# A change to a kernel

A Trainium2 kernel in raw Bass. Each change is traced through the code before it is run; then its result is given, and at the end why.

## The inputs

From the reference program:

~~~python
D_MODEL = 1024
BATCH = 1
SEQ = 512
DEPTH = 2
DEC_BATCH = 1
DEC_SEQ = 32
PAST_LEN = 1024
CHUNK = 64
Q_BLOCK = 128
N_MEM = 256
EPS = 1e-6
NEG_BIG = -1e30
EXP_CLIP = 80.0
FOX_HEADS = 8
FOX_DIM = 64
FOX_BIAS_INIT = 2.0
MLA_HEADS = 4
MLA_Q_RANK = 384
MLA_KV_RANK = 256
MLA_NOPE = 128
MLA_ROPE = 64
MLA_V = 128
ROPE_THETA = 10000.0
HG_HEADS = 4
HG_DK = 128
HG_DV = 128
X_HEADS = 4
X_DIM = 128
D_FF = 4 * D_MODEL
N_BRANCH = 3
BRANCH_W = 512
IN_SIZES = (FOX_HEADS * FOX_DIM, FOX_HEADS * FOX_DIM, FOX_HEADS * FOX_DIM, FOX_HEADS,
            MLA_Q_RANK, MLA_KV_RANK, MLA_ROPE,
            HG_HEADS * HG_DK, HG_HEADS * HG_DK, HG_HEADS * HG_DV, HG_HEADS * HG_DV,
            D_MODEL, D_MODEL, D_MODEL)
D_IN = sum(IN_SIZES)
kernel_name = 'hybrid_streaming_encoder_step'
~~~

The reference program's inputs, by name, type and shape:

~~~text
x_prompt: float32 [1, 512, 1024]
x_sample: float32 [1, 32, 1024]
cache_fox_k: float32 [2, 1, 1024, 8, 64]
cache_fox_v: float32 [2, 1, 1024, 8, 64]
cache_fox_logf: float32 [2, 1, 1024, 8]
cache_mla_ckv: float32 [2, 1, 1024, 256]
cache_mla_kpe: float32 [2, 1, 1024, 64]
state_hgrn: float32 [2, 1, 4, 128, 128]
cache_mem_k: float32 [2, 1, 256, 4, 128]
cache_mem_v: float32 [2, 1, 256, 4, 128]
mem_prompt: float32 [1, 256, 1024]
w_in: float32 [2, 1024, 7368]
b_fox: float32 [2, 8]
g_mla_q: float32 [2, 384]
w_mla_uq: float32 [2, 384, 768]
g_mla_kv: float32 [2, 256]
w_mla_ukv: float32 [2, 256, 1024]
g_hgrn_out: float32 [2, 128]
lb_hgrn: float32 [2, 512]
w_branch: float32 [2, 3, 512, 1024]
w_out: float32 [2, 1024, 1024]
w_xq: float32 [2, 1024, 512]
w_mem_k: float32 [2, 1024, 512]
w_mem_v: float32 [2, 1024, 512]
w_xo: float32 [2, 512, 1024]
w_up: float32 [2, 1024, 4096]
w_down: float32 [2, 4096, 1024]
g_norm: float32 [2, 6, 1024]
~~~

## The kernel

This version passes the check below. Parts that the changes do not touch are left out, as marked.

~~~python
from contextlib import ExitStack
import numpy as np
import concourse.bass as bass
from concourse import mybir
F32 = mybir.dt.float32
F32R = mybir.dt.float32r
U8 = mybir.dt.uint8
ALU = mybir.AluOpType
ACT = mybir.ActivationFunctionType
AX = mybir.AxisListType
P = 128
D_MODEL, SEQ, DEPTH, DEC_SEQ, PAST_LEN = 1024, 512, 2, 32, 1024
CHUNK, N_MEM, EPS, NEG_BIG, EXP_CLIP = 64, 256, 1e-6, -1e30, 80.0
FOX_HEADS, FOX_DIM = 8, 64
MLA_HEADS, MLA_Q_RANK, MLA_KV_RANK, MLA_NOPE, MLA_ROPE, MLA_V = 4, 384, 256, 128, 64, 128
ROPE_THETA = 10000.0
HG_HEADS, HG_DIM = 4, 128
X_HEADS, X_DIM = 4, 128
D_FF = 4 * D_MODEL
NT = SEQ + DEC_SEQ
HALF = NT // 2
TB = SEQ // P
KT = D_MODEL // P
# ... lines 24 to 29 left out
MLP_GROUPS = D_FF // D_MODEL
# ... lines 31 to 37 left out
K_ID, K_ONES, K_CAUSAL, K_CHUNK, K_SAMPLE, K_ROT = 0, 128, 256, 384, 512, 544
K_COS, K_SIN, K_RESET, K_SEL = 672, 672 + NT, 672 + 2 * NT, 672 + 3 * NT
K_HEAD = K_SEL + 256
K_END = K_HEAD + FOX_HEADS
# ... lines 42 to 47 stand in the diff
class Turns:
    def __init__(self):
        self.fills, self.uses, self.of, self.layer = {}, {}, {}, None
    def add(self, bank, name, parts=1):
# ... lines 52 to 66 left out
def weight_slots():
# ... lines 68 to 86 left out
    w_in(C_HF, 4, "hf"), w_in(C_HG, 4, "hg"), w_in(C_HQ, 4, "hq"), w_in(C_HI, 4, "hi")
# ... lines 88 to 94 left out
    for g in range(MLP_GROUPS):
# ... lines 96 to 115 left out
def plan_layer(t, count, layer):
    t.layer = layer
    def gemm(*names):
        for n in names:
            if n in THIRDS:
                t.add(THIRDS[n][0], (n, 0)), t.add(THIRDS[n][1], (n, 1))
                continue
            t.add(f"G{count['g'] % 2}", n)
            count["g"] += 1
# ... lines 125 to 130 left out
        for tb in range(TB + 1):
# ... lines 132 to 160 left out
    def branch(b, memory=False):
        for j in range(KT // 2):
# ... lines 163 to 166 left out
            for i in MEMORY_AT.get((b, j), ()):
                gemm(memory_name(i))
    stat(0)
    gemm(*[("fq", n) for n in range(4)], *[("fk", n) for n in range(4)], ("ff", 0), *[("fv", n) for n in range(4)])
    tokens("fk")
    for tb in range(TB + 1):
# ... lines 173 to 176 left out
    for g in range(2):
# ... lines 178 to 180 left out
        if g == 0:
            gemm(*[("foxs", 1, "KT", j) for j in range(4)])
# ... lines 183 to 188 left out
    gemm(*[("cq", n) for n in range(QT)])
    gemm(("ckv", 0))
    stat(1)
    gemm(*[("ckv", n) for n in range(1, MT)], ("kpe", 0))
# ... lines 193 to 195 left out
    gemm(*[("qn", h) for h in range(4)], ("qpe", 0), ("qpe", 1))
# ... lines 197 to 201 left out
    for h in range(4):
        gemm(("kn", h))
    for tb in range(TB):
        gemm(("vm", tb))
# ... lines 206 to 209 left out
    branch(1)
    gemm(*[(k, n) for k in ("hf", "hg", "hq", "hi") for n in range(4)])
    gate("hi"), gate("hi 2")
# ... lines 213 to 220 stand in the diff
                tr(("hg", "O", h - 1)), tr(("hg", "Os", h - 1))
            if h < HG_HEADS and lv in HG_GATE_AT:
                a = HG_GATE_AT.index(lv)
                t.add(("A0", "A1")[a], (("gate", 2, HG_GATE + h), a))
        if h < HG_HEADS:
            tr(("hg", "kdT", h)), tr(("hg", "kdTs", h))
        if h == HG_HEADS - 1:
            gate("kd")
    gate("hg")
    gemm(*[("hg", "feat", f) for f in range(4)])
    branch(2, memory=True)
    for n in range(KT):
        gemm(("out", n), *[memory_name(i) for i in MEMORY_AT.get(("out", n), ())])
# ... lines 234 to 238 left out
    gemm(*[("xq", n) for n in range(4)])
# ... lines 240 to 242 left out
    gemm(*[("xo", n) for n in range(KT)])
    stat(5)
    stat(6)
    for g in range(MLP_GROUPS):
        gemm(*[("up", g, n) for n in range(KT)])
        if g == MLP_GROUPS - 1 and layer + 1 < DEPTH:
            tr(("vec",))
        gemm(*[("down", g, n) for n in range(KT)])
# ... lines 251 to 264 left out
def hybrid_encoder(nc, A, O):
    with ExitStack() as ctx:
# ... lines 267 to 284 left out
        masks = sb("level_masks", [P, NL, P], U8)
# ... lines 286 to 292 left out
        acc_rs = sb("square_sum_and_rs", [P, 2, NT])
        acc, rs, PT = acc_rs[:, 0, :], acc_rs[:, 1, :], acc_rs
        eg = sb("gate_exp", [P, 2, NT])
# ... lines 296 to 303 left out
        R = alternatives(
# ... lines 305 to 314 left out
            [("hgap0", [P, 2176], F32), ("ho_tok", [P, TB, 512], F32), ("hsq", [P, HG_DIM], F32),
             ("hST", [P, TB, P], F32), ("hAT", [P, 2, TB, P], F32),
             ("hATs", [DEC_SEQ, 2, DEC_SEQ], F32), ("hkdT", [P, TB, P], F32), ("hkdTs", [DEC_SEQ, P], F32),
             ("hS0", [P, HG_HEADS, P], F32), ("hSf", [P, HG_HEADS, P], F32),
# ... lines 319 to 322 left out
        S = alternatives(
# ... lines 324 to 329 left out
            [("ckv", [P, MT, NT], F32), ("wukv", [P, MT, 1024], F32),
             ("qn", [P, 4, NT], F32), ("qpe", [P, 2, NT], F32), ("kn", [P, 4, SEQ], F32),
# ... lines 332 to 340 left out
            [("hq", [P, 4, NT], F32), ("hf", [P, 4, NT], F32), ("hk", [P, 4, NT], F32), ("hg", [P, 4, NT], F32),
             ("hv", [P, TB, 512], F32), ("hv_s", [DEC_SEQ, 512], F32), ("ho_s", [DEC_SEQ, 512], F32),
             ("hE", [P, 2, NT], F32)],
# ... lines 344 to 358 left out
        BANK = {"G0": psum[:, 0:2, :], "G1": psum[:, 2:4, :], "A0": psum[:, 4, :], "A1": psum[:, 5, :],
                "T": psum[:, 6, :], "O": psum[:, 7, :]}
        SCORES = psum[:, 4:7, :].rearrange("p a b -> p (a b)")
        ident, ones = cst[:, K_ID:K_ID + P], cst[:, K_ONES:K_ONES + P]
# ... lines 363 to 368 stand in the diff
        high_split, weights_split = sem("high_split"), sem("weights_split")
        vector_chain, scalar_chain = sem("vector_chain"), sem("scalar_chain")
        square_ready, square_sum_ready, rs_ready = sem("square_ready"), sem("square_sum_ready"), sem("rs_ready")
# ... lines 372 to 376 left out
        hl_diff, hl_exp, hl_scaled = sem("hl_diff"), sem("hl_exp"), sem("hl_scaled")
        hd_diff, hd_exp, hd_scaled = sem("hd_diff"), sem("hd_exp"), sem("hd_scaled")
        zeros_ready = sem("zeros_ready")
        sigmoid_ready = sem("sigmoid_ready")
        r_hi_ready, r_lo_ready = sem("r_hi_ready"), sem("r_lo_ready")
# ... lines 382 to 393 left out
        PER_LAYER = [
            (square_ready, sum(NORMS)), (square_sum_ready, len(NORMS) - len(PE_SUMS)), (rs_ready, len(NORMS)),
            (h32_ready, KT), (h_hi_ready, H_PARTS), (h_lo_ready, H_PARTS), (x_ready, 3 * KT),
            (cqn_ready, 1), (rope_ready, 3), (row_max, 68), (sample_probs, 4), (o_hi_ready, 19),
# ... lines 398 to 404 stand in the diff
            (DMA["out"], 32), (DMA["x_out"], 16), (DMA["x_back"], 16)]
        def since(s, n):
            return n + layer_now[0] * next(per for of, per in PER_LAYER if of is s)
# ... lines 408 to 410 left out
        def filled(eng, name, part=None, l=None):
            bank, fills, _, parts = turn(name, l)
            eng.wait_ge(FILLED[bank], fills + (parts if part is None else part))
# ... lines 414 to 416 left out
        def bank_free(pe, name):
            bank, _, uses, _ = turn(name)
            if uses:
                pe.wait_ge(EMPTIED[bank], uses)
            return BANK[bank]
        def bank_of(name):
            return BANK[turn(name)[0]]
        def one_bank(bank):
            return bank[:, 0, :] if len(bank.shape) == 3 else bank
        def fill_sem(name):
            return FILLED[turn(name)[0]]
# ... lines 428 to 431 left out
        def pieces(name):
            if name in THIRDS:
                return [((name, a), bank_of((name, a))[:, 0:HALF], slice(a * HALF, (a + 1) * HALF)) for a in range(2)]
# ... lines 435 to 441 left out
        def g_tile(name, rows=P):
            return bank_of(name)[0:rows, :, 0:HALF]
# ... lines 444 to 521 left out
                                    w_hi[:, at % SPLIT, :].bitcast(F32), ALU.subtract).then_inc(weights_split, 1)
        def level_view(tile, lv):
            w = 2 * LEVELS[lv]
            return tile[:, 0:SEQ if w > DEC_SEQ else NT].rearrange("p (b w) -> p b w", w=w)
# ... lines 526 to 532 stand in the diff
            emptied(pool, ("br", 1, KT - 1)), emptied(pool, ("br", 1, KT - 2))
            nc.gpsimd.memset(R["hAT"][:, :, :, :], 0.0).then_inc(zeros_ready, 1)
# ... lines 535 to 544 stand in the diff
        def pool_layer(pool, l):
            for s in range(N_SLOTS):
                if not SLOT_OF["gate", 2, HG_GATE] <= s < SLOT_OF["gate", 2, HG_GATE + HG_HEADS]:
                    split_slot(pool, l, s)
# ... lines 549 to 558 left out
        def gemm(pe, name, hi, lo, cols=(0, NT), wait_h=None, wait_r=None):
            G = bank_free(pe, name)
            whi, wlo = slot_weights(pe, name)
            kt = whi.shape[1]
            n = cols[1] - cols[0]
            parts = [(0, HALF), (HALF, NT)] if n == NT else [cols]
            order = [(k, a) for a in range(len(parts)) for k in range(kt)]
            if wait_h is not None or wait_r is not None:
                order = [(k, a) for k in range(kt) for a in range(len(parts))]
            for k, a in order:
                c0, c1 = parts[a]
                if a == 0 and wait_h is not None:
                    pe.wait_ge(h_lo_ready, since(h_lo_ready, wait_h + k + 1))
                if a == 0 and wait_r is not None:
                    pe.wait_ge(r_lo_ready, since(r_lo_ready, wait_r + k + 1))
                dst = G[:, a, 0:c1 - c0]
                pe.matmul(dst, whi[:, k, :], hi[:, k, c0:c1], start=k == 0, stop=False)
                pe.matmul(dst, whi[:, k, :], lo[:, k, c0:c1], start=False, stop=False)
                last = pe.matmul(dst, wlo[:, k, :], hi[:, k, c0:c1], start=False, stop=k == kt - 1)
            last.then_inc(fill_sem(name), 1)
        SQUARES = {0: S["sqx"], 4: sq, 6: sq}
        def square_tile(pe, k, t):
            pe.wait_ge(square_ready, since(square_ready, SQ0[k] + t + 1))
            for a in range(2):
                name = ("stat", k, a)
                dst = bank_free(pe, name) if t == 0 else bank_of(name)
                last = pe.matmul(dst[:, 0:HALF], ones, SQUARES[k][:, t, a * HALF:(a + 1) * HALF],
                                 start=t == 0, stop=t == KT - 1)
                if t == KT - 1:
                    last.then_inc(fill_sem(name), 1)
        def norm_products(pe, k, names, hi, lo, base):
            banks, split = [], []
            for name in names:
                banks.append(bank_free(pe, name))
                split.append(slot_weights(pe, name))
            for t in range(KT):
                pe.wait_ge(h_lo_ready, since(h_lo_ready, base + t + 1))
                for name, G, (whi, wlo) in zip(names, banks, split):
# ... lines 597 to 602 left out
                    if t == KT - 1:
                        last.then_inc(fill_sem(name), 1)
# ... lines 605 to 608 left out
        def half_product(pe, name, a, hi, lo):
# ... lines 610 to 616 left out
            last.then_inc(fill_sem((name, a)), 1)
# ... lines 618 to 623 left out
        def stat(pe, k):
            pe.wait_ge(square_sum_ready, since(square_sum_ready, k + 1 - sum(j < k for j in PE_SUMS)))
            for a in range(2):
                dst = bank_free(pe, ("stat", k, a))
                pe.matmul(dst[:, 0:HALF], ones, acc[:, a * HALF:(a + 1) * HALF], start=True, stop=True) \
                    .then_inc(fill_sem(("stat", k, a)), 1)
        def transposes(pe, name, pieces):
# ... lines 631 to 634 left out
            last.then_inc(fill_sem(name), 1)
# ... lines 636 to 638 left out
        def tokens(pe, kind, tiles):
            for tb in range(TB + 1):
# ... lines 641 to 647 left out
                last.then_inc(fill_sem((kind, "tok", tb)), 1)
        def attention(pe, kind, scores, values, dv, prepare):
            units = prompt_units(HEADS[kind])
            for i in range(len(units) + 3):
                if i < len(units):
                    qb, h = units[i]
                    dst = bank_free(pe, (kind, "S", i))[:, 0:keys(kind, qb)]
                    scores(pe, qb, h, dst).then_inc(fill_sem((kind, "S", i)), 1)
# ... lines 656 to 660 left out
                if i >= 3:
# ... lines 662 to 670 left out
                    last.then_inc(fill_sem(name), 1)
# ... lines 672 to 674 left out
        def sample_transposes(pe, kind, n_keys):
            Ps, _ = SBUF_P[kind]
            pe.wait_ge(sample_probs, since(sample_probs, SPROB[kind]))
            for j, b0 in enumerate(range(0, n_keys, 512)):
# ... lines 679 to 683 left out
                last.then_inc(fill_sem((kind, "PT", j)), 1)
# ... lines 685 to 701 left out
        def branch(pe, b):
            if b < 2:
                emptied(pe, (("fox", "mla")[b], "feat", 3))
            for n in range(0, KT, 2):
                gemm(pe, ("br", b, n), r_hi, r_lo, wait_r=0 if (b, n) == (2, 0) else None)
# ... lines 707 to 715 left out
        def pe_fox(pe):
# ... lines 717 to 722 left out
            gemm(pe, ("ff", 0), h_hi, h_lo, wait_h=H0)
# ... lines 724 to 728 left out
            for tb in range(TB + 1):
                c0, c1 = (P * tb, P * tb + P) if tb < TB else (SEQ, NT)
                name = ("flogf", tb)
                pe.matmul(bank_free(pe, name)[0:c1 - c0, 0:FOX_HEADS], S["flogT"][:, c0:c1],
                          ident[0:FOX_HEADS, 0:FOX_HEADS], start=True, stop=True).then_inc(fill_sem(name), 1)
# ... lines 734 to 736 left out
            for j in range(2):
# ... lines 738 to 742 left out
                last.then_inc(fill_sem(name), 1)
# ... lines 744 to 752 left out
            def cached_keys(name):
                _, g, _, j = name
                f, half = j // 2, j % 2
# ... lines 756 to 759 left out
            for g in range(2):
# ... lines 761 to 763 left out
                for bank, c0, c1 in chunks(("A0", "A1", "T")):
# ... lines 765 to 773 left out
                    last.then_inc(fill_sem((kind, "S", bank)), 1)
# ... lines 775 to 789 left out
                last.then_inc(fill_sem((kind, "PV")), 1)
# ... lines 791 to 793 left out
        def rot(pe, j, tile):
            for a in range(2):
                name = ("rot", j, a)
                pe.matmul(bank_free(pe, name)[:, 0:HALF], cst[:, K_ROT:K_ROT + P], tile[:, a * HALF:(a + 1) * HALF],
                          start=True, stop=True).then_inc(fill_sem(name), 1)
        def pe_mla(pe):
# ... lines 800 to 814 left out
            for n in range(6):
                name = ("qn", n) if n < 4 else ("qpe", n - 4)
                G = bank_free(pe, name)
# ... lines 818 to 823 left out
                last.then_inc(fill_sem(name), 1)
# ... lines 825 to 833 left out
            for h in range(4):
                G = bank_free(pe, ("kn", h))
# ... lines 836 to 838 left out
                last.then_inc(fill_sem(("kn", h)), 1)
            for tb in range(TB):
                G = bank_free(pe, ("vm", tb))
# ... lines 842 to 845 left out
                last.then_inc(fill_sem(("vm", tb)), 1)
# ... lines 847 to 853 left out
            def latent(name):
                kind = name[1]
                if kind == "ckvT":
                    c, half = name[2] // 2, name[2] % 2
# ... lines 858 to 864 left out
                else:
                    emptied(pe, ("mlas", "wukT", 0)), emptied(pe, ("mlas", "wukT", 1))
                    dst = one_bank(bank_free(pe, name))
                    for c in range(MT):
                        for h in range(4):
                            last = pe.matmul(dst[:, P * c + 32 * h:P * c + 32 * h + 32],
                                             R["wukT"][:, h, P * c:P * c + P], qn[:, h, SEQ:NT], start=True, stop=True)
                    last.then_inc(fill_sem(name), 1)
            attention(pe, "mla", scores, lambda b, h: vm[:, b, P * h:P * h + P], MLA_V, latent)
            emptied(pe, ("mlas", "qabs"))
            for bank, c0, c1 in chunks(("A0", "A1", "T")):
                dst = bank_free(pe, ("mlas", "S", bank))
                old = c0 < PAST_LEN
                for c in range(MT):
                    k = R["ckvT"][:, c, c0:c1] if old else ckv[:, c, SEQ:NT]
                    pe.matmul(dst[:, 0:c1 - c0], R["qabs"][:, c, :], k, start=c == 0, stop=c == MT - 1)
                for j in range(4):
                    r = 64 * (j % 2)
                    k = R["kpeT"][r:r + 64, c0:c1] if old else kpe[r:r + 64, SEQ:NT]
                    last = pe.matmul(dst[32 * j:32 * j + 32, 0:c1 - c0], qpe[r:r + 64, j // 2, SEQ:NT], k,
                                     start=False, stop=True, skip_group_check=True)
                last.then_inc(fill_sem(("mlas", "S", bank)), 1)
            gate_product(pe, ("mlas", "S"))
            sample_transposes(pe, "mlas", CACHED)
            dst = bank_free(pe, ("mlas", "PV"))
# ... lines 890 to 895 left out
            last.then_inc(fill_sem(("mlas", "PV")), 1)
            gate_product(pe, ("mlas", "PV"))
            emptied(pe, ("mlas", "PV"))
            dst = bank_free(pe, ("mlas", "o"))
# ... lines 900 to 903 left out
            last.then_inc(fill_sem(("mlas", "o")), 1)
            to_features(pe, "mla")
            branch(pe, 1)
        def pe_hgrn(pe):
            hq, lc, hk = S["hq"], S["hf"], S["hk"]
            for kind in ("hf", "hg", "hq", "hi"):
                for n in range(4):
                    gemm(pe, (kind, n), h_hi, h_lo)
            gate_product(pe, "hi"), gate_product(pe, "hi 2")
            emptied(pe, ("hi", 3)), emptied(pe, ("hi", 2))
# ... lines 914 to 934 stand in the diff
                for tb in range(TB):
                    last = pe.matmul(dst[:, P * tb:P * tb + P], R["hkdT"][:, tb, :], S["hv"][:, tb, P * h:P * h + P],
                                     start=True, stop=True)
                last.then_inc(fill_sem(("hg", "U", h)), 1)
                dst = bank_free(pe, ("hg", "Us", h))
                pe.matmul(dst[:, 0:P], R["hkdTs"][:, :], S["hv_s"][:, P * h:P * h + P], start=True, stop=True) \
                    .then_inc(fill_sem(("hg", "Us", h)), 1)
            def outputs(h):
                emptied(pe, ("hgA", h, NL - 1))
                emptied(pe, ("hg", "U", h))
                dst = bank_free(pe, ("hg", "O", h))
# ... lines 946 to 952 left out
                last.then_inc(fill_sem(("hg", "O", h)), 1)
                if h == 0:
                    pe.wait_ge(DMA["state"], since(DMA["state"], 16))
                dst = bank_free(pe, ("hg", "Os", h))
                pe.matmul(dst[0:DEC_SEQ, 0:P], R["hATs"][:, h % 2, :], S["hv_s"][:, P * h:P * h + P],
                          start=True, stop=False)
                pe.matmul(dst[0:DEC_SEQ, 0:P], R["hqd"][:, SEQ:NT], R["hS0"][:, h, :], start=False, stop=True) \
                    .then_inc(fill_sem(("hg", "Os", h)), 1)
            for h in range(HG_HEADS + 1):
                for lv in range(NL):
                    if h < HG_HEADS:
# ... lines 964 to 968 left out
                    if h < HG_HEADS and lv in HG_GATE_AT:
                        half_product(pe, ("gate", 2, HG_GATE + h), HG_GATE_AT.index(lv), h_hi, h_lo)
                if h < HG_HEADS:
# ... lines 972 to 974 left out
                    transposes(pe, ("hg", "kdTs", h), [(kd[:, SEQ:NT], 0)])
                if h == HG_HEADS - 1:
                    gate_product(pe, "kd")
            gate_product(pe, "hg")
            for f in range(4):
                emptied(pe, ("hg", "O", f)), emptied(pe, ("hg", "Os", f))
                name = ("hg", "feat", f)
                G = bank_free(pe, name)
                for tb in range(TB):
                    pe.transpose(G[:, 0, P * tb:P * tb + P], R["ho_tok"][:, tb, P * f:P * f + P], ident)
                pe.transpose(G[:, 1, 0:DEC_SEQ], S["ho_s"][:, P * f:P * f + P], ident[0:DEC_SEQ, 0:DEC_SEQ]) \
                    .then_inc(fill_sem(name), 1)
            branch(pe, 2)
        def pe_layer(pe):
# ... lines 989 to 991 left out
            for n in range(KT):
                gemm(pe, ("out", n), h_hi, h_lo, wait_h=MERGED if n == 0 else None)
# ... lines 994 to 1019 left out
            last.then_inc(fill_sem(("xs", "S", "A0")), 1)
# ... lines 1021 to 1026 left out
            last.then_inc(fill_sem(("xs", "PV")), 1)
# ... lines 1028 to 1032 left out
            for g in range(MLP_GROUPS):
# ... lines 1034 to 1040 left out
                for n in range(KT):
                    gemm(pe, ("down", g, n), r_hi, r_lo, wait_r=4 + g * KT if n == 0 else None)
            stat(pe, 7)
        def act_code():
# ... lines 1045 to 1053 left out
            def rs_of(act, k, features):
# ... lines 1055 to 1060 left out
                exp(rs, acc, scale=-0.5).then_inc(rs_ready, 1)
# ... lines 1062 to 1111 left out
                            scale=SCALE[kind], accum_out=rsum[:, i:i + 1]).then_inc(empty_sem((kind, "S", i)), 1)
# ... lines 1113 to 1118 left out
            def sample(act, kind, n_keys, o_out, prepared=()):
# ... lines 1120 to 1130 left out
                for j, c0 in enumerate(range(0, n_keys, 512)):
# ... lines 1132 to 1137 left out
                    else:
                        copy(PTs[0:DEC_SEQ, 4 * j, :], bank_of(name)[0:DEC_SEQ, 0:P]).then_inc(empty_sem(name), 1)
# ... lines 1140 to 1149 left out
            def o_high(act, kind):
                copy(r_hi[:, 0:4, SEQ:NT], O_S[kind][:, :, :]).then_inc(o_hi_ready, 1)
                for f in range(4):
                    name = (kind, "feat", f)
                    filled(act, name)
                    copy(r_hi[:, f, 0:SEQ], bank_of(name)).then_inc(o_hi_ready, 1)
# ... lines 1156 to 1160 left out
            def sigmoid(act, name, e):
# ... lines 1162 to 1166 left out
                exp(e, e, scale=-1.0).then_inc(sigmoid_ready, 1)
            def memory_keep(act, at):
                for i in MEMORY_AT.get(at, ()):
# ... lines 1170 to 1172 left out
                    copy(tile[:, name[1], :], bank_of(name)[:, 0, 0:N_MEM]).then_inc(empty_sem(name), 1)
# ... lines 1174 to 1235 left out
            def act_mla(act, l):
# ... lines 1237 to 1255 left out
                for kind, tile in (("kn", S["kn"]), ("vm", S["vm"])):
                    for m in range(4):
                        filled(act, (kind, m))
                        copy(tile[:, m, :], bank_of((kind, m))[:, 0, :]).then_inc(empty_sem((kind, m)), 1)
# ... lines 1260 to 1274 left out
            def act_hgrn(act, l):
                hf, hk, hE = S["hf"], S["hk"], S["hE"]
# ... lines 1277 to 1291 left out
                for h in range(HG_HEADS):
# ... lines 1293 to 1301 left out
                    exp(hk[:, h, :], te, scale=-1.0).then_inc(hz_scalar, 1)
# ... lines 1303 to 1306 left out
                def keep_kd(h):
                    name = ("hg", "kdT", h)
                    filled(act, name)
                    copy(R["hkdT"][:, :, :], bank_of(name).rearrange("p (b c) -> p b c", b=TB)) \
# ... lines 1311 to 1313 left out
                    copy(R["hkdTs"][:, :], bank_of(name)[0:DEC_SEQ, 0:P]).then_inc(empty_sem(name), 1)
                def output_blocks(h):
                    prompt, new = ("hg", "O", h), ("hg", "Os", h)
                    return [(bank_of(prompt)[:, P * tb:P * tb + P], P) for tb in range(TB)] + \
                        [(bank_of(new)[0:DEC_SEQ, 0:P], DEC_SEQ)]
# ... lines 1319 to 1337 left out
                            chain(ins)
                        else:
                            ins.then_inc(empty_sem(("hg", "O" if tb < TB else "Os", h)), 1)
                for h in range(HG_HEADS):
# ... lines 1342 to 1348 stand in the diff
                        if h and lv == 1:
                            keep_kd(h - 1)
                        if lv == 2:
                            sigmoids(act, 2, *((HG_GATE + h - 1,) if h else (0, 1)))
# ... lines 1353 to 1358 left out
                        if lv == 5:
                            act.wait_ge(hd_diff, since(hd_diff, h + 1))
                            chain(exp(R["hqd"][:, :], hf[:, h, :]))
                            chain(exp(R["hkd"][:, :], R["hkd"][:, :], scale=-1.0))
                            lcp = hf[:, h, 0:SEQ].rearrange("p (b w) -> p b w", w=P)
                            chain(exp(small[:, 16:16 + TB], lcp[:, :, P - 1]))
                            exp(small[:, 16 + TB:17 + TB], hf[:, h, NT - 1:NT]).then_inc(hd_exp, 1)
                keep_kd(HG_HEADS - 1)
                output_squares(HG_HEADS - 1), output_scales(HG_HEADS - 1)
                keep_outputs(HG_HEADS - 1)
                sigmoids(act, 2, 5, 6)
                emptied(act, ("hg", "Us", HG_HEADS - 1))
# ... lines 1371 to 1375 left out
                for f in range(4):
                    emptied(act, ("hg", "feat", f))
                    copy(r_hi[:, f, :], hE[:, f % 2, :]).then_inc(r_hi_ready, 1)
# ... lines 1379 to 1412 left out
            def act_mlp(act):
                for g in range(MLP_GROUPS):
                    for m in range(KT):
# ... lines 1416 to 1420 left out
                        nc.scalar.activation(r_hi[:, m, :], S["t1"][:, m % 2, :], ACT.Square).then_inc(r_hi_ready, 1)
# ... lines 1422 to 1438 left out
        def dve_code():
# ... lines 1440 to 1460 left out
            def x_low(v, t, base, gcol, hi, lo, l):
                v.wait_ge(h_hi_ready, since(h_hi_ready, base + t + 1))
                V.scalar_tensor_tensor(lo[:, t, :], x[:, t, :], gT(gcol + t, gcol + t + 1, l), hi[:, t, :].bitcast(F32),
                                       ALU.mult, ALU.subtract).then_inc(h_lo_ready, 1)
            def post(v, k, gcol, tmp, *then):
                v.wait_ge(rs_ready, since(rs_ready, k + 1))
                for t in range(KT + 2):
                    if t < KT:
                        n[0] += 1
                        V.scalar_tensor_tensor(tmp[:, t, :], U[:, t, :], gT(gcol + t, gcol + t + 1), rs,
                                               ALU.mult, ALU.mult).then_inc(vector_chain, 1)
# ... lines 1472 to 1476 left out
            def to_tokens(v, kind, prompt, sample, cols):
                for tb in range(TB + 1):
# ... lines 1479 to 1481 left out
                    V.tensor_copy(dst, bank_of(name)[0:dst.shape[0], 0:cols]).then_inc(empty_sem(name), 1)
# ... lines 1483 to 1554 left out
            def merge(v, b):
                for m in range(KT):
                    v.wait_ge(sigmoid_ready, since(sigmoid_ready, GATE0[b] + m + 1))
                    name, g = ("br", b, m), GT[:, m, :]
                    filled(v, name)
                    if b == 0:
                        V.tensor_tensor(both(U[:, m, :]), g_tile(name), both(g), ALU.mult).then_inc(empty_sem(name), 1)
# ... lines 1562 to 1569 left out
            def vectors(v, l):
                name = ("vec",)
                filled(v, name)
                V.tensor_copy(gT_both[:, l, 0:V_ROWS], bank_of(name)[:, 0:V_ROWS]).then_inc(empty_sem(name), 1)
# ... lines 1574 to 1588 left out
            def h_parts(v):
                for t in range(KT + 1):
# ... lines 1591 to 1596 left out
                    if t < KT:
                        V.scalar_tensor_tensor(U[:, t, :], x[:, t, :], gT(V_NORM + t, V_NORM + t + 1), rs,
                                               ALU.mult, ALU.mult).then_inc(h32_ready, 1)
# ... lines 1600 to 1616 left out
            def dve_fox(v):
# ... lines 1618 to 1620 left out
                V.scalar_tensor_tensor(e0, flog, -1.0, flog, ALU.mult, ALU.max).then_inc(ff_vector, 1)
# ... lines 1622 to 1644 left out
                for j in range(2):
# ... lines 1646 to 1648 left out
                    V.tensor_tensor_scan(ncums[:, 512 * j:512 * j + 512], e0[:, 0:512], bank_of(name)[0:FOX_HEADS, :],
                                         init, ALU.mult, ALU.subtract).then_inc(empty_sem(name), 1)
                    emptied(v, name)
                V.tensor_tensor_scan(ncums[:, PAST_LEN:CACHED], e0[:, 0:DEC_SEQ], flog[:, SEQ:NT],
                                     ncums[:, PAST_LEN - 1:PAST_LEN], ALU.mult, ALU.subtract).then_inc(ncum_ready, 1)
# ... lines 1654 to 1662 left out
            def rope(v, j, tile):
                t = eg[:, 0, :]
                for a in range(2):
# ... lines 1666 to 1668 left out
                    V.tensor_tensor(t[:, c], bank_of(name)[:, 0:HALF], SIN[:, c], ALU.mult).then_inc(empty_sem(name), 1)
# ... lines 1670 to 1700 left out
            def dve_hgrn(v):
                hq, hf, hk, hg, hE = S["hq"], S["hf"], S["hk"], S["hg"], S["hE"]
                ta, tb_, tc, td, te = eg[:, 0, :], eg[:, 1, :], acc, rs, hE[:, 0, :]
                for h in range(HG_HEADS):
                    z = hf[:, h, :]
                    emptied(v, ("hf", h))
                    step(v, V.scalar_tensor_tensor(ta, z, -1.0, z, ALU.mult, ALU.max))
                    V.tensor_scalar(tc, z, -1.0, EXP_CLIP, ALU.mult, ALU.min).then_inc(hz_vector, 1)
                    v.wait_ge(hz_scalar, since(hz_scalar, 2 + 2 * h))
                    lb, one_less = small[:, 24 + h:25 + h], small[:, 28 + h:29 + h]
                    step(v, V.tensor_scalar(tc, tc, lb, 1.0, ALU.mult, ALU.add))
                    step(v, V.tensor_scalar(td, tc, SMALL, 1.0, ALU.mult, ALU.max))
# ... lines 1713 to 1717 left out
                    step(v, V.tensor_scalar(hk[:, h, :], hk[:, h, :], one_less, None, ALU.mult))
# ... lines 1719 to 1721 left out
                    V.tensor_tensor_scan(te, cst[:, K_RESET:K_RESET + NT], z, 0.0, ALU.mult, ALU.add) \
# ... lines 1723 to 1727 left out
                AT, ATs = R["hAT"], R["hATs"]
                items = [(h, lv) for h in range(HG_HEADS) for lv in range(len(LEVELS))]
                def scale(i):
# ... lines 1731 to 1747 stand in the diff
                    ins = V.copy_predicated(AT[:, h % 2, :, :], mask, G[:, 0, :].rearrange("p (b t) -> p b t", b=TB))
                    if lv == NL - 1 or LEVELS[lv] < DEC_SEQ:
                        ins = V.copy_predicated(ATs[:, h % 2, :], masks[0:DEC_SEQ, lv, 0:DEC_SEQ],
                                                G[0:DEC_SEQ, 1, 0:DEC_SEQ])
# ... lines 1752 to 1755 left out
                def decay_differences(h):
                    kd, lc = R["hkd"], hf[:, h, :]
                    if h:
                        filled(v, ("hg", "kdT", h - 1)), filled(v, ("hg", "kdTs", h - 1))
                    ends = lc[:, 0:SEQ].rearrange("p (b w) -> p b w", w=P)
                    V.tensor_tensor(kd[:, 0:SEQ].rearrange("p (b w) -> p b w", w=P), ends,
                                    ends[:, :, P - 1:P].to_broadcast([P, TB, P]), ALU.subtract)
                    V.tensor_scalar(kd[:, SEQ:NT], lc[:, SEQ:NT], lc[:, NT - 1:NT], None, ALU.subtract) \
                        .then_inc(hd_diff, 1)
                def decay_scale(h):
                    v.wait_ge(hd_exp, since(hd_exp, h + 1))
                    V.tensor_tensor(R["hqd"][:, :], hq[:, h, :], R["hqd"][:, :], ALU.mult)
                    V.tensor_tensor(R["hkd"][:, :], hk[:, h, :], R["hkd"][:, :], ALU.mult).then_inc(hd_scaled, 1)
                def states(h):
                    name = ("hg", "U", h)
                    filled(v, name)
                    bank, ST = bank_of(name), R["hST"]
                    step(v, V.tensor_copy(ST[:, 0, :], bank[:, 0:P]))
                    for tb in range(1, TB - 1):
                        step(v, V.scalar_tensor_tensor(ST[:, tb, :], ST[:, tb - 1, :], small[:, 16 + tb:17 + tb],
                                                       bank[:, P * tb:P * tb + P], ALU.mult, ALU.add))
                    V.scalar_tensor_tensor(R["hSf"][:, h, :], ST[:, TB - 2, :], small[:, 15 + TB:16 + TB],
                                           bank[:, P * (TB - 1):P * TB], ALU.mult, ALU.add) \
                        .then_inc(empty_sem(name), 1)
                def new_state(h):
                    filled(v, ("hg", "Os", h))
                    name = ("hg", "Us", h)
                    filled(v, name)
                    V.scalar_tensor_tensor(R["hS0"][:, h, :], R["hS0"][:, h, :], small[:, 16 + TB:17 + TB],
                                           bank_of(name)[:, 0:P], ALU.mult, ALU.add).then_inc(empty_sem(name), 1)
# ... lines 1786 to 1797 stand in the diff
                    if h and lv == HG_STEP_U + 1:
                        states(h - 1)
                    if h and lv == HG_STEP_O + 1:
                        new_state(h - 1)
                    if lv == 4:
                        decay_differences(h)
                    if lv == len(LEVELS) - 1:
                        decay_scale(h)
                h = HG_HEADS - 1
                choose(h, len(LEVELS) - 1)
# ... lines 1808 to 1814 left out
                v.wait_ge(sigmoid_ready, since(sigmoid_ready, 2 * KT + HG_HEADS))
                for f in range(5):
                    if f < 4:
# ... lines 1818 to 1821 left out
                        V.scalar_tensor_tensor(hE[:, f % 2, :], bank_of(name).rearrange("p a n -> p (a n)")[:, 0:NT],
                                               gT(V_HG, V_HG + 1), hg[:, f, :], ALU.mult, ALU.mult) \
                            .then_inc(empty_sem(name), 1)
                    if f:
                        t = f - 1
                        v.wait_ge(r_hi_ready, since(r_hi_ready, t + 1))
                        V.tensor_tensor(r_lo[:, t, :], hE[:, t % 2, :], r_hi[:, t, :].bitcast(F32), ALU.subtract) \
                            .then_inc(r_lo_ready, 1)
                merge(v, 2)
            def dve_cross(v):
                low(v, KT - 1, MERGED, U)
                square_sum(v, 3, sq)
                for kind, tile in (("memk", S["mk_tok"]), ("memv", S["mv_tok"])):
                    for b in range(MB):
                        name = (kind, "tok", b)
                        filled(v, name)
                        V.tensor_copy(tile[:, b, :], bank_of(name)).then_inc(empty_sem(name), 1)
# ... lines 1839 to 1851 left out
            def dve_mlp(v):
                v.wait_ge(DMA["out"], since(DMA["out"], 32))
                v.wait_ge(rs_ready, since(rs_ready, 7))
                for g in range(MLP_GROUPS):
                    for m in range(KT + 1):
                        i = g * KT + m
                        if m < KT:
                            t1 = S["t1"][:, m % 2, :]
                            if i >= 2:
                                v.wait_ge(r_hi_ready, since(r_hi_ready, 4 + i - 1))
                            for part, src, c in pieces(("up", g, m)):
                                filled(v, part)
                                V.scalar_tensor_tensor(like(t1[:, c], src), src, 0.0, like(rs[:, c], src),
                                                       ALU.max, ALU.mult).then_inc(empty_sem(part), 1)
                        if m:
                            v.wait_ge(r_hi_ready, since(r_hi_ready, 4 + i))
# ... lines 1868 to 1932 left out
        def _(pe):
            layer_now[0] = "in"
            pe.wait_ge(ident_loaded, 16)
            for j, (tb, c) in enumerate(x_pieces()):
# ... lines 1937 to 1944 left out
                last.then_inc(fill_sem(("x", j)), 1)
# ... lines 1946 to 1949 left out
            for c in range(2):
# ... lines 1951 to 1953 left out
                for tb in range(TB + 1):
# ... lines 1955 to 1959 left out
                    last.then_inc(fill_sem(name), 1)
        @block.scalar
        def _(act):
# ... lines 1963 to 1975 left out
            for c in range(2):
                for tb in range(TB + 1):
# ... lines 1978 to 1980 left out
                    nc.scalar.copy(dst, bank_of(name)[0:dst.shape[0], :]).then_inc(empty_sem(name), 1)
        @block.vector
        def _(v):
# ... lines 1984 to 1998 left out
            nc.vector.tensor_copy(masks[:, :, :], S["mask32"][:, :, :]).then_inc(vector_chain, 1)
# ... lines 2000 to 2007 left out
_OUTS = {
    "y_prompt": (1, SEQ, D_MODEL), "y_sample": (1, DEC_SEQ, D_MODEL),
    "p_fox_k": (DEPTH, 1, SEQ, FOX_HEADS, FOX_DIM), "p_fox_v": (DEPTH, 1, SEQ, FOX_HEADS, FOX_DIM),
    "p_fox_logf": (DEPTH, 1, SEQ, FOX_HEADS), "p_mla_ckv": (DEPTH, 1, SEQ, MLA_KV_RANK),
    "p_mla_kpe": (DEPTH, 1, SEQ, MLA_ROPE), "p_hgrn_state": (DEPTH, 1, HG_HEADS, HG_DIM, HG_DIM),
# ... lines 2013 to 2015 left out
    "s_mla_kpe": (DEPTH, 1, DEC_SEQ, MLA_ROPE), "s_hgrn_state": (DEPTH, 1, HG_HEADS, HG_DIM, HG_DIM),
}
def shape_constants():
# ... lines 2019 to 2026 left out
    half = MLA_ROPE // 2
    for m in range(P):
        if m % MLA_ROPE < half:
            c[m + half, K_ROT + m] = -1.0
        else:
            c[m - half, K_ROT + m] = 1.0
    freq = np.float32(ROPE_THETA) ** (-np.arange(half, dtype=np.float32) / np.float32(half))
    pos = np.concatenate([np.arange(SEQ), PAST_LEN + np.arange(DEC_SEQ)]).astype(np.float32)
    ang = (pos[None, :] * freq[:, None]).astype(np.float32)
    c[:, K_COS:K_COS + NT] = np.tile(np.cos(ang), (P // half, 1))
    c[:, K_SIN:K_SIN + NT] = np.tile(np.sin(ang), (P // half, 1))
# ... lines 2038 to 2040 left out
            c[4 * g + h, K_SEL + P * g + 32 * h:K_SEL + P * g + 32 * h + 32] = 1.0
    for h in range(FOX_HEADS):
        c[[h, LOW_ROWS + h], K_HEAD + h] = 1.0
    masks = np.zeros((P, NL, P), np.float32)
# ... lines 2045 to 2050 stand in the diff
        select[l, :, 1:l + 1] = 1.0
    return {"constants": c, "level_masks": masks, "lb_select": select}
def kernel(**inputs):
    import numpy as _np
# ... lines 2055 to 2061 left out
    for name, a in given.items():
        arrays[f"in_{name}"] = a
        A[name] = nc.dram_tensor(f"in_{name}", a.shape, _mybir.dt.from_np(a.dtype), kind="ExternalInput").ap()
    for name, shape in _OUTS.items():
# ... lines 2066 to 2069 left out
~~~

## The check

Each version is built for the chip and then run in the instruction-level simulator with its race detector on. The run must end, and the outputs must be finite and agree with the reference within bounds. A version can fail by a data race, a semaphore race, a deadlock, NaN or inf, wrong values, a read of memory that it has not written, or a refusal by the build. The simulator fills memory that was never written with NaN and refuses most reads of bytes that still belong to an earlier tile. The race detector takes semaphore waits and drains, with what follows from them, as order. Queue order serves between TensorE's matmuls and transposes, except in the row-tile case below; on another engine it does not order a compute instruction's write after an earlier compute instruction's read, whatever the distance. It also counts as data races, when nothing orders them, two engines on one PSUM bank and 32-partition quadrant, reads included; two matmuls from different row tiles of one tiling mode into one bank and quadrant; and two Pool instructions in which different Q7 cores both read or both write the same 16 partitions, the cores being counted from each operand's start partition. A wait on an engine's compute instruction covers its earlier compute instructions. Most reads of SBUF or PSUM bytes last written under another tensor's name are refused, padding included.

## Change 1, to the kernel above

~~~diff
--- before.py
+++ after.py
@@ -42,6 +42,7 @@
 V_NORM, V_CQ, V_CKV, V_HG, V_LB, V_ROWS = 0, 48, 51, 53, 54, 62
 LEVELS = [64, 32, 16, 8, 4, 2, 1]
 NL = len(LEVELS) + 1
+WIDE = 3
 LOW_ROWS = 32
 BIG, SMALL = 2.0 ** 60, 2.0 ** -60
 assert PAST_LEN % CHUNK == 0 and DEC_SEQ <= CHUNK
@@ -213,8 +214,8 @@
     tokens("hi")
     for h in range(HG_HEADS + 1):
         for lv in range(NL):
-            if h < HG_HEADS:
-                gemm(("hgA", h, lv))
+            if h < HG_HEADS and (lv == 0 or lv >= WIDE):
+                gemm(("hgA", h, max(lv, WIDE - 1)))
             if h and lv == HG_STEP_U:
                 t.add("A0", ("hg", "U", h - 1)), t.add("A1", ("hg", "Us", h - 1))
             if h and lv == HG_STEP_O:
@@ -363,6 +364,7 @@
         COS, SIN = cst[:, K_COS:K_COS + NT], cst[:, K_SIN:K_SIN + NT]
         SEL = cst[0:FOX_HEADS, K_SEL:K_SEL + 256]
         sq = R["sq"]
+        RING = [S["hE"][:, 0, :], S["hE"][:, 1, :], eg[:, 0, :], eg[:, 1, :], acc, rs]
         FILLED = {b: sem(f"filled_{b}") for b in BANK}
         EMPTIED = {b: sem(f"emptied_{b}") for b in BANK}
         raw_arrived = [sem(f"raw_arrived_{r}") for r in range(RAW)]
@@ -398,7 +400,7 @@
             (ff_vector, 2), (ff_scalar, 1), (ncum_ready, 1), (hz_vector, 1 + 3 * HG_HEADS),
             (hz_scalar, 1 + 2 * HG_HEADS), (hl_diff, HG_HEADS * len(LEVELS)), (hl_exp, HG_HEADS * len(LEVELS)),
             (hl_scaled, HG_HEADS * len(LEVELS)), (hd_diff, HG_HEADS), (hd_exp, HG_HEADS), (hd_scaled, HG_HEADS),
-            (zeros_ready, 4), (sigmoid_ready, 4 + 3 * KT), (r_hi_ready, 4 + MLP_GROUPS * KT),
+            (zeros_ready, 2), (sigmoid_ready, 4 + 3 * KT), (r_hi_ready, 4 + MLP_GROUPS * KT),
             (r_lo_ready, 4 + MLP_GROUPS * KT), (DMA["vecs"], VECS), (DMA["columns"], 32), (DMA["state"], 16), (DMA["foxc"], 64),
             (DMA["wuq"], 32 * QT), (DMA["wukv"], 16), (DMA["mlac"], 48), (DMA["mem"], 16), (DMA["xsc"], 32),
             (DMA["clogf"], 16), (DMA["k_out"], 32), (DMA["v_out"], 64), (DMA["ckv_out"], 64), (DMA["mem_out"], 32),
@@ -526,7 +528,7 @@
         def hg_difference(eng, i):
             h, lv = i // len(LEVELS), i % len(LEVELS)
             half = LEVELS[lv]
-            e, w = level_view(S["hE"][:, i % 2, :], lv), level_view(S["hf"][:, h, :], lv)
+            e, w = level_view(RING[i % len(RING)], lv), level_view(S["hf"][:, h, :], lv)
             eng.tensor_tensor(e, w, w[:, :, half - 1:half].to_broadcast(list(e.shape)), ALU.subtract) \
                 .then_inc(hl_diff, 1)
         def pool_hgrn(pool, l):
@@ -535,10 +537,10 @@
             nc.gpsimd.memset(R["hATs"][:, :, :], 0.0).then_inc(zeros_ready, 1)
             split_slot(pool, l, SLOT_OF["gate", 2, HG_GATE])
             pool.wait_ge(hz_vector, since(hz_vector, 1 + 3 * HG_HEADS))
-            nc.gpsimd.memset(eg[:, :, :], 0.0).then_inc(zeros_ready, 1)
-            nc.gpsimd.memset(acc_rs[:, :, :], 0.0).then_inc(zeros_ready, 1)
             for i in range(2, HG_HEADS * len(LEVELS)):
-                pool.wait_ge(hl_scaled, since(hl_scaled, i - 1))
+                if i >= len(RING):
+                    h, lv = divmod(i - len(RING), len(LEVELS))
+                    filled(pool, ("hgA", h, max(lv, WIDE - 1)))
                 hg_difference(nc.gpsimd, i)
                 if i % len(LEVELS) == len(LEVELS) - 1 and i // len(LEVELS) < HG_HEADS - 1:
                     split_slot(pool, l, SLOT_OF["gate", 2, HG_GATE + 1 + i // len(LEVELS)])
@@ -914,21 +916,28 @@
             tokens(pe, "hi", [R["hviT"][:, n, :] for n in range(4)])
             emptied(pe, ("hi", "tok", TB)), emptied(pe, ("hi", "tok", TB - 1))
             def products(h, lv):
-                name = ("hgA", h, lv)
-                G = bank_free(pe, name)
+                name = ("hgA", h, max(lv, WIDE - 1))
+                G = bank_free(pe, name) if lv == 0 or lv >= WIDE else bank_of(name)
                 diagonal = lv == NL - 1
                 if not diagonal:
                     i = h * len(LEVELS) + lv
                     pe.wait_ge(hl_scaled, since(hl_scaled, i + 1))
-                    q, k = eg[:, i % 2, :], acc_rs[:, i % 2, :]
+                    q = k = RING[i % len(RING)]
                 else:
                     q, k = hq[:, h, :], hk[:, h, :]
-                for tb in range(TB):
+                if lv < WIDE:
+                    w = LEVELS[lv]
+                    for s0 in range(0, SEQ, 2 * w):
+                        r = s0 % P
+                        last = pe.matmul(G[r:r + w, 0, s0 + w:s0 + 2 * w], k[:, s0:s0 + w], q[:, s0 + w:s0 + 2 * w],
+                                         start=True, stop=True)
+                for tb in range(TB if lv >= WIDE else 0):
                     last = pe.matmul(G[:, 0, P * tb:P * tb + P], k[:, P * tb:P * tb + P], q[:, P * tb:P * tb + P],
                                      start=True, stop=True)
                 if diagonal or LEVELS[lv] < DEC_SEQ:
                     last = pe.matmul(G[0:DEC_SEQ, 1, 0:DEC_SEQ], k[:, SEQ:NT], q[:, SEQ:NT], start=True, stop=True)
-                last.then_inc(fill_sem(name), 1)
+                if lv >= WIDE - 1:
+                    last.then_inc(fill_sem(name), 1)
             def state_updates(h):
                 emptied(pe, ("hg", "kdTs", h)), emptied(pe, ("hg", "kdT", h))
                 dst = bank_free(pe, ("hg", "U", h))
@@ -1342,7 +1351,7 @@
                     for lv, half in enumerate(LEVELS):
                         i = h * len(LEVELS) + lv
                         n_tok = SEQ if 2 * half > DEC_SEQ else NT
-                        e = hE[:, i % 2, 0:n_tok].rearrange("p (b w) -> p b w", w=2 * half)
+                        e = RING[i % len(RING)][:, 0:n_tok].rearrange("p (b w) -> p b w", w=2 * half)
                         act.wait_ge(hl_diff, since(hl_diff, i + 1))
                         chain(exp(e[:, :, half:], e[:, :, half:]))
                         exp(e[:, :, 0:half], e[:, :, 0:half], scale=-1.0).then_inc(hl_exp, 1)
@@ -1731,17 +1740,14 @@
                     h, lv = items[i]
                     half = LEVELS[lv]
                     v.wait_ge(hl_exp, since(hl_exp, i + 1))
-                    if i >= 2:
-                        filled(v, ("hgA", *items[i - 2]))
-                    e = level_view(hE[:, i % 2, :], lv)
-                    V.tensor_tensor(level_view(eg[:, i % 2, :], lv)[:, :, half:],
-                                    level_view(hq[:, h, :], lv)[:, :, half:], e[:, :, half:], ALU.mult)
-                    V.tensor_tensor(level_view(acc_rs[:, i % 2, :], lv)[:, :, 0:half], level_view(hk[:, h, :], lv)[:, :, 0:half],
+                    e = level_view(RING[i % len(RING)], lv)
+                    V.tensor_tensor(e[:, :, half:], level_view(hq[:, h, :], lv)[:, :, half:], e[:, :, half:], ALU.mult)
+                    V.tensor_tensor(e[:, :, 0:half], level_view(hk[:, h, :], lv)[:, :, 0:half],
                                     e[:, :, 0:half], ALU.mult).then_inc(hl_scaled, 1)
                 def choose(h, lv):
                     name = ("hgA", h, lv)
                     filled(v, name)
-                    if lv:
+                    if lv >= WIDE:
                         emptied(v, ("hgA", h, lv - 1))
                     G = bank_of(name)
                     mask = masks[:, lv, :].unsqueeze(1).to_broadcast([P, TB, P])
@@ -1786,12 +1792,12 @@
                 hg_difference(V, 0), hg_difference(V, 1)
                 gate(v, "hi"), gate(v, "hi 2")
                 to_tokens(v, "hi", S["hv"], S["hv_s"], 512)
-                v.wait_ge(zeros_ready, since(zeros_ready, 4))
+                v.wait_ge(zeros_ready, since(zeros_ready, 2))
                 for i, (h, lv) in enumerate(items):
                     scale(i)
-                    if lv:
+                    if lv >= WIDE:
                         choose(h, lv - 1)
-                    elif h:
+                    elif h and lv == 0:
                         choose(h - 1, len(LEVELS) - 1)
                         choose(h - 1, NL - 1)
                         between(h - 1)
@@ -2045,6 +2051,7 @@
     s, t = i[:, None], i[None, :]
     for n, w in enumerate(LEVELS):
         masks[:, n, :] = (s // (2 * w) == t // (2 * w)) & (s % (2 * w) < w) & (t % (2 * w) >= w)
+    masks[:, WIDE - 1, :] = masks[:, 0:WIDE, :].max(axis=1)
     masks[:, NL - 1, :] = s == t
     select = np.zeros((DEPTH, P, DEPTH), np.float32)
     for l in range(DEPTH):
~~~

### Trace

1. The hunks in order:
   - `WIDE = 3`.
   - The plan gives levels 0..2 of a head one G turn, `("hgA", h, 2)`.
   - `RING` has six tiles: hE0, hE1, eg0, eg1, acc, rs.
   - `zeros_ready` goes from 4 to 2 per layer.
   - `hg_difference` writes `RING[i % 6]`.
   - Pool loses two memsets and the `hl_scaled` wait, and gains `filled(...)` for i >= 6.
   - PE issues small block matmuls for levels 0..2, with q = k = ring tile, and fills once at level 2.
   - ACT's `exp` works on the ring tile.
   - DVE's `scale` works in place without its `filled` wait; `choose` starts at level 2.
   - The DVE loop chooses from lv >= 3.
   - Mask 2 becomes the union of masks 0..2.

2. Turn counts. The plan adds name 2 at lv 0, then names 3..7: six per head, an even number as eight was. PE calls `bank_free` at lv 0 and lv >= 3, and increments when `lv >= WIDE - 1`, so six fills. `choose` runs for lv-1 = 2..5 in the loop. Levels 6 and 7 follow at the next head's lv 0, and after the loop `choose(h, len(LEVELS) - 1)` is printed. The tail after that is left out. The counts match.

3. Do the small matmuls overlap in the bank?
   - Level 0, w=64, s0=0: rows 0..63, columns 64..127.
   - Level 1, w=32: s0=0 gives rows 0..31, columns 32..63; s0=64 gives rows 64..95, columns 96..127.
   - Level 2, w=16: s0=32 gives rows 32..47, columns 48..63; s0=96 gives rows 96..111, columns 112..127. The last, s0=480, gives r=96 and columns 496..511.

   The areas are disjoint, and the starts are 0, 32, 64 or 96. All have K=128, so no two row tiles meet. Each has `start=True, stop=True`. The Trainium skill's PSUM page says that such a start clears bits and not data, so earlier blocks survive.

4. Does `choose(h, 2)` read unwritten PSUM? It reads all of `G[:, 0, :]`. Four `("kn", h)` turns filled 512-column banks on both G0 and G1 beforehand, as ACT's read `bank_of((kind, m))[:, 0, :]` into a SEQ-wide tile shows. Old finite data sits under a zero mask. The union mask names exactly the blocks of step 3. For the sample, `masks[0:32, 2, 0:32]` holds only s<16, t>=16, since levels 0 and 1 need t >= 32. `LEVELS[2]` = 16 < 32, so the sample matmul is issued at level 2. This agrees.

5. Is q = k numerically right? The first half holds k·exp(-(difference)), the second half q·exp(difference). The mask picks s from the first half and t from the second, so the right factors meet. The unwanted products were zero before; the factors now are exponentials of decays with the sign that keeps them at most 1, so they stay finite. The zero fill is no longer needed. For levels 0 and 1 columns SEQ:NT are neither written nor read.

6. Ring reuse. For i=6 the pool waits for `("hgA", 0, 2)`, filled after `hl_scaled` 3. For i=7 and i=8 it is the same name; for i=9 it is `("hgA", 0, 3)`. For i=27, item 21 is (3, 0), so `("hgA", 3, 2)` needs item 23 scaled. The needed item is never later than i-4, so there is no cycle. The fill implies that PE has read the tile, and before that DVE scaled it and ACT exponentiated it. Data reuse from i=6 on is closed by `filled(pool, ...)`.

7. Removed waits in `scale`. The old `filled` guarded eg and acc_rs against PE reads. Now `scale` writes the tile whose difference the pool issued only after that fill, reached through `hl_diff` and `hl_exp`. The chain holds where `hl_diff` itself tells the right thing, which needs its own check.

8. `choose` for level 2 has no self wait. The AT slot is `h % 2`. Its last PE reader is `outputs(h-2)`, and `new_state(h-2)` waited for `("hg", "Os", h-2)` during head h-1. That closes the write after read.

9. Pool's early trips, i=2..5. Before, i=2 had `pool.wait_ge(hl_scaled, since(hl_scaled, 1))`. `scale(0)` is issued on DVE after `hg_difference(V, 0), hg_difference(V, 1)`, and a wait on its increment covers those earlier DVE instructions. So both DVE increments of `hl_diff` stood before Pool's first. Now i=2 goes from `hz_vector` 13 straight to `hg_difference(nc.gpsimd, 2)`, which also does `.then_inc(hl_diff, 1)`.

10. Does anything else put DVE's differences 0 and 1 before Pool's 2? `hz_vector` is incremented in the preparation, whose printed part precedes the two differences. After them DVE has the gates and `to_tokens`. The place of the thirteenth increment is not printed. Old Pool used it to release the memset of eg and acc_rs, that is, as the end of the preparation's scratch use. Pool's `zeros_ready` waits and `split_slot` lie before or beside this and do not look at `hl_diff`. The new `filled` starts at i=6. Nothing printed orders them.

11. Consequence with numbers for layer 0. DVE adds 1 for item 0 and 1 for item 1 while Pool adds up to 4 for items 2..5. ACT waits `hl_diff >= 1` and then touches RING[0]. Pool's item 2 can meet that wait, leaving `exp` on hE0 unordered against DVE's subtract. The same holds for `hl_diff >= 2`. The skill says that engines run independently and meet only through semaphores. A wait that the increment of either of two unordered engines can meet is a semaphore race; the unordered hE0 access follows from it.

12. Are ring tiles 2..5 themselves free at `hz_vector` 13? The old memsets wrote the same eg and acc_rs bytes after exactly that wait, with no other, and DVE's gates ran beside them. The difference also reads `S["hf"]`, whose final write lies in left-out lines; no verdict rests on it.

13. At the end, DVE's feature stage writes hE, last read by PE for items 24 and 25, levels 3 and 4 of head 3. `choose(3, 3)` and `choose(3, 4)` waited for those fills, so this is ordered.

14. Weighing: layout, masks, turns and reuse come out right. The lost order between DVE's two `hl_diff` increments and Pool's first four is exposed at the first HGRN phase of layer 0. The expected first report is a semaphore race on `hl_diff`; a data race on the hE tile is the alternative name for the same gap. It would pass only if the unprinted thirteenth `hz_vector` increment followed both differences.

Verdict before the run: it fails with a semaphore race (chance of passing: 9 in 100).

### Result

The version failed with a semaphore race.

~~~text
SemaphoreRace: Pool (I-1052) increments semaphore 135:hl_diff from 2 to 3 and is not ordered after Activation (I-22610)'s wait for it >= 1, which can be met by DVE (I-25463) (incremented it to 1) and also by this update: on hardware the wait may pass after either.
~~~

## Why change 1 failed

Another version passed the same check. Against the failing version:

~~~diff
--- before.py
+++ after.py
@@ -538,6 +538,8 @@
             split_slot(pool, l, SLOT_OF["gate", 2, HG_GATE])
             pool.wait_ge(hz_vector, since(hz_vector, 1 + 3 * HG_HEADS))
             for i in range(2, HG_HEADS * len(LEVELS)):
+                if i < 4:
+                    pool.wait_ge(hl_scaled, since(hl_scaled, i - 1))
                 if i >= len(RING):
                     h, lv = divmod(i - len(RING), len(LEVELS))
                     filled(pool, ("hgA", h, max(lv, WIDE - 1)))
~~~

`hl_diff` has two writers: DVE runs `hg_difference(V, 0), hg_difference(V, 1)`, and Pool does items 2 and up. The old Pool loop began with `pool.wait_ge(hl_scaled, since(hl_scaled, i - 1))`. At i=2 that needs `scale(0)` done. `scale(0)` is behind both DVE differences and waits `hl_exp` 1, which ACT raises only after its `hl_diff` wait for 1. The change deletes this wait, and its substitute `filled(pool, ...)` starts at `i >= len(RING)`, which is 6. Pool's item 2 then follows only `hz_vector` 13. Its increment, 2 to 3 in the run, is ordered neither after ACT's wait for 1 nor after the DVE increment that this wait counted, so either engine's increment can meet that wait. The Pool instruction named is likely item 2.

The rule comes from the message: an update that could also meet a wait must be ordered after it or after the increments that the wait counted. The repair restores `pool.wait_ge(hl_scaled, since(hl_scaled, i - 1))` for i=2 and 3, which puts both DVE increments and ACT's wait for 1 before Pool's update for item 2, and ACT's wait for 2 before its update for item 3. That is a real order, so it cures the fault. Whether the wait at i=2 alone suffices is not run.

A chip could be harmed: the Trainium skill's architecture page says engines synchronize only through semaphores, so ACT may exponentiate hE0 before DVE's subtraction lands. Such a run on a chip is not run.

The trace in hindsight. Steps 9 to 11 decided it: the deleted `hl_scaled` wait, two unordered incrementers of `hl_diff`, ACT's wait for 1. Step 5 is false in "The unwanted products were zero before". The old `eg[:, i % 2, :]` kept second halves from earlier levels: item 0 wrote columns 64 to 127 of slot 0, while item 2 rewrote only 16 to 31 of each 32, so 64 to 79 stayed nonzero. The mask, not zeros, discarded those products. Step 10 left open where the thirteenth `hz_vector` increment stands; the reported lack of order shows that it does not follow both DVE differences. Step 10 is also false in "Pool's `zeros_ready` waits": in the printed code Pool's memsets increment `zeros_ready`, and DVE waits for it. Step 12's argument for the ring tiles stands on the printed old memsets, which wrote the same bytes after the same wait in a version that passed; only its read of `S["hf"]` rested on left-out lines, and the passing run covers that read only with the added waits present.

To carry over. When a deeper ring replaces a per-item wait, check whether that wait also ordered two engines that increment one counting semaphore. A reuse wait that starts only after the ring is full leaves the handover from the first incrementer to the second open.
